# Encoder block and two multi-branch mixer layers over 256 tokens

A Trainium2 kernel in Tile, and a series of changes to it. Each change is traced through the code, then its result is given.

Weights stream in blocks through `_dma`, and `_split` turns each part into a rounded `hi` and a remainder `lo`, so that `mm3` forms a product from three matmuls. The generators `lin` and `lin_t` issue those matmuls into PSUM tiles and yield between groups; at each yield `drive` advances the active side generators, such as `attention` and `rglru`, by one step. Results of `lin` are consumed when `flush` empties `pend`, except a last pair with `fine`, which like `lin_t` calls `consume` directly, and work put off with `defer` is emitted by later calls of `tick`. Tiles of one tag share a fixed number of slots, and dependencies on a tile's earlier accesses in the code supply the semaphore waits, so a reader is ordered only behind writers emitted before it.

## The inputs

The reference program's inputs, by name, type and shape:

~~~text
x: float32 [1, 256, 1024]
mem: float32 [1, 256, 1024]
positions: int32 [1, 256]
norm_mix_g: float32 [1, 1024]
w_in: float32 [1, 1024, 2560]
conv_w: float32 [1, 4, 512]
conv_b: float32 [1, 512]
rg_a_w: float32 [1, 2, 8, 64, 64]
rg_a_b: float32 [1, 2, 8, 64]
rg_x_w: float32 [1, 2, 8, 64, 64]
rg_x_b: float32 [1, 2, 8, 64]
rg_lambda: float32 [1, 2, 512]
w_out: float32 [1, 1024, 1024]
norm_cross_g: float32 [1, 1024]
norm_mem_g: float32 [1, 1024]
w_cq: float32 [1, 1024, 512]
w_ck: float32 [1, 1024, 512]
w_cv: float32 [1, 1024, 512]
w_co: float32 [1, 512, 1024]
norm_mlp_g: float32 [1, 1024]
w_mlp_in: float32 [1, 1024, 4096]
w_mlp_out: float32 [1, 4096, 1024]
norm_final_g: float32 [1024]
ln_mix_2: float32 [2, 1024]
w_in_2: float32 [2, 1024, 6944]
mla_g_qa_2: float32 [2, 384]
mla_w_uq_2: float32 [2, 384, 384]
mla_g_kva_2: float32 [2, 128]
mla_w_ukv_2: float32 [2, 128, 512]
mla_g_qn_2: float32 [2, 96]
mla_g_kn_2: float32 [2, 96]
diff_g_qn_2: float32 [2, 32]
diff_g_kn_2: float32 [2, 32]
diff_lq1_2: float32 [2, 32]
diff_lk1_2: float32 [2, 32]
diff_lq2_2: float32 [2, 32]
diff_lk2_2: float32 [2, 32]
diff_g_sub_2: float32 [2, 64]
hgrn_lb_logits_2: float32 [2, 2, 256]
hgrn_g_on_2: float32 [2, 64]
w_branch_2: float32 [2, 4, 256, 1024]
w_out_2: float32 [2, 1024, 1024]
ln_ffn_2: float32 [2, 1024]
w_gate_up_2: float32 [2, 1024, 5632]
w_down_2: float32 [2, 2816, 1024]
~~~

## The kernel

This version passes the check below. Parts that the changes do not touch are left out, as marked.

~~~python
import math
from contextlib import ExitStack
import numpy as np
import concourse.bass as bass
import concourse.tile as tile
from concourse import mybir
from concourse._compat import with_exitstack
F32 = mybir.dt.float32
F32R = mybir.dt.float32r
BF16 = mybir.dt.bfloat16
I32 = mybir.dt.int32
U8 = mybir.dt.uint8
AF = mybir.ActivationFunctionType
OP = mybir.AluOpType
AX = mybir.AxisListType.X
PSUM = bass.MemoryType.PSUM
T = 256
D = 1024
KD = D // 128
EPS = 1e-6
FF2 = 2816
TB = 8
LAYERS = 2
BRANCHES = (1, 0, 2, 3)
G4 = 17
WARM = 36
HA = 200
HR = 100
HT = 0
HF = 0
HM = 100
HX = 0
HP = 0
H2 = 12
A0, A1 = 2, 4
X0, X1 = 1, 3
D0, D1 = 2, 3
M0, M1 = 1, 2
NL, NX = 3, 4
NW = 5
SB = 8
OFF = {}
_o = 0
for _n, _w in (("c_q", 384), ("c_kv", 128), ("k_rope", 32), ("fnet", 256), ("dq", 256), ("dk", 256),
               ("dv", 256), ("hq", 256), ("hi", 256), ("hff", 256), ("hfb", 256), ("hg", 256),
               ("gate", 4096)):
    OFF[_n] = (_o, _w)
    _o += _w
def _cols(name):
    o, w = OFF[name]
    return np.arange(o, o + w)
def _forget_cols():
    f, b = _cols("hff").reshape(4, 64), _cols("hfb").reshape(4, 64)
    return np.stack([f, b], 1).reshape(-1)
# ... lines 55 to 61 left out
    def f(key, idx, cols):
        p.append((key, idx, cols, "F"))
    def t(key, idx, cols):
        p.append((key, idx, cols, "T"))
# ... lines 66 to 109 left out
class Cols:
    def __init__(self):
        self.at, self.parts, self.n = {}, [], 0
    def add(self, name, a):
# ... lines 114 to 117 left out
    def array(self):
        return np.concatenate(self.parts, axis=1)
# ... lines 120 to 122 left out
def rep(v, n):
    return np.tile(np.asarray(v), n)
# ... lines 125 to 128 left out
def params(inp):
# ... lines 130 to 134 left out
    c.add("invf", np.tile((f32(10000.0) ** (-np.arange(32, dtype=f32) / f32(32))).astype(f32), 4))
# ... lines 136 to 170 left out
def constants():
# ... lines 172 to 174 left out
    c.add("sgn", np.tile(np.repeat([-1.0, 1.0], 32), 2))
    c.add("ssum", np.tile(np.eye(64), (2, 2)))
# ... lines 177 to 224 left out
def halves():
    z = []
    for li in range(7):
        b = 1 << li
        f = np.concatenate([np.zeros(b), np.ones(b)])
        z.append(np.concatenate([np.tile(f, (64, 1)), np.tile(1 - f, (64, 1))], 0))
    return np.concatenate(z, 1)
def bc(ap, shape):
    return ap.to_broadcast(shape)
class Kern:
    def __init__(self, ctx, tc, a, pcols, ccols, dbg=None, depth=5, ahead=2):
        self.tc, self.nc = tc, tc.nc
        self.a = a
        self.pc, (self.cc, self.cc2) = pcols, ccols
        self.dbg = dbg or {}
        self.depth, self.ahead = depth, ahead
        pool = lambda n, b, **k: ctx.enter_context(tc.tile_pool(name=n, bufs=b, **k))
        self.cst = pool("cst", 1)
        self.sw = pool("sw", 1)
        self.wp = pool("wp", 3)
        self.gp = pool("gp", 16)
        self.sp = pool("sp", 4)
        self.pl = pool("pl", NL, space=PSUM)
        self.px = pool("px", NX, space=PSUM)
        self.po = pool("po", 8 - NL - NX, space=PSUM)
        self.nblk = a["W"].shape[0]
        self.blk_dma = {}
        self.blk_split = {}
        self.nd = self.ns = 0
        self.ti = self.pi = 0
        self.parts = [(t, 4) for t in range(0, 32, 4)]
        self.parts += [(t, SB) for t in range(32, self.nblk * TB, SB)]
        self.deferred = []
        self.pend = []
        self.plan = []
        for key, idx, cols, kind in plan():
            self.plan.append((key, idx, len(cols), kind))
        self.seg = 0
    def g4(self, name, dt=F32, shape=None):
        return self.gp.tile(shape or [128, 4, T], dt, name=name, tag="g4", bufs=G4)
    def small(self, name, n, dt=F32):
        return self.sp.tile([128, n], dt, name=name, tag="small", bufs=24)
    def ps(self, name):
        return self.px.tile([128, 512], F32, name=name, tag="px")
    def pso(self, name):
        return self.po.tile([128, 512], F32, name=name, tag="po")
    def psl(self, name):
        return self.pl.tile([128, 512], F32, name=name, tag="pl")
    def C(self, name):
        o, n = self.cc.at[name]
        return self.ct[:, o:o + n]
    def G(self, name):
        o, n = self.pc.at[name]
        return self.pt[:, o:o + n]
    def dump(self, name, ap, lo=None):
        if name in self.dbg:
            if lo is not None:
# ... lines 282 to 285 left out
    def _dma(self):
        if self.nd >= self.nblk:
            return
        w = self.wp.tile([128, TB * 128], F32, name="w", tag="w", bufs=NW)
        if self.nd < 32 // TB:
            n = 512
            for i in range(TB // 4):
                k = TB // 4 * self.nd + i
                self.nc.sync.dma_start(self.h[:, k:k + 1], self.a["xT"][:, k:k + 1])
                self.nc.sync.dma_start(w[:, i * n:(i + 1) * n], self.a["W"][self.nd][:, i * n:(i + 1) * n])
        else:
            self.nc.sync.dma_start(w, self.a["W"][self.nd])
        self.blk_dma[self.nd] = w
        self.nd += 1
    def _split(self):
        t0, size = self.parts[self.ns]
        b, o = divmod(t0, TB)
        while self.nd < min(b + self.depth, self.nblk):
            self._dma()
        w = self.blk_dma[b][:, o * 128:(o + size) * 128]
        if o + size == TB:
            self.blk_dma.pop(b)
        hi = self.wp.tile([128, SB * 128], F32R, name="whi", tag="whi", bufs=4)[:, :size * 128]
        lo = self.wp.tile([128, SB * 128], F32R, name="wlo", tag="wlo", bufs=4)[:, :size * 128]
        self.nc.scalar.activation(hi, w, AF.Copy)
        self.nc.vector.tensor_tensor(lo, w, hi.bitcast(F32), op=OP.subtract)
        self.blk_split[self.ns] = (hi, lo)
        self.ns += 1
    def wtile(self, n=1):
        t0, size = self.parts[self.pi]
        while self.ns < min(self.pi + 1 + self.ahead, len(self.parts)):
            self._split()
        o = self.ti - t0
        assert o + n <= size
        hi, lo = self.blk_split[self.pi]
        self.ti += n
        if o + n == size:
            self.blk_split.pop(self.pi)
            self.pi += 1
        return hi[:, o * 128:(o + n) * 128], lo[:, o * 128:(o + n) * 128]
    def segment(self, key, idx, ncols, kind):
        assert self.plan[self.seg] == (key, idx, ncols, kind), (self.plan[self.seg], key, idx, ncols, kind)
        self.seg += 1
    def mm3(self, out, wh, wl, xh, xl, first, last, shared=False):
        mm = self.nc.tensor.matmul
        mm(out, wh, xh, start=first, stop=False, skip_group_check=shared)
        mm(out, wh, xl, start=False, stop=False, skip_group_check=shared)
        mm(out, wl, xh, start=False, stop=last, skip_group_check=shared)
    def split(self, hi, lo, src, scale=1.0):
        nc = self.nc
        nc.scalar.activation(hi, src, AF.Copy, scale=scale)
        if isinstance(scale, float) and scale == 1.0:
            nc.vector.tensor_tensor(lo, src, hi.bitcast(F32), op=OP.subtract)
        else:
            nc.vector.scalar_tensor_tensor(lo, src, scale, hi.bitcast(F32), op0=OP.mult, op1=OP.subtract)
    def rpow(self, name, src, n, mul, add):
        v = self.small("v", n)
        self.nc.vector.tensor_scalar(v, src, mul, add, op0=OP.mult, op1=OP.add)
        r = self.small(name, n)
        self.nc.gpsimd.tensor_tensor(r, v, self.mhalf[:, :n], op=OP.pow)
        return r
    def bcast(self, r, cols, name):
        out = self.ps(name).rearrange("p (c t) -> p c t", t=T)
        for i, s in enumerate(cols):
            for h in range(2):
                x = r[:, h, s]
                n = x.shape[1]
                if n == 1:
                    src = x.to_broadcast([128, 128])
                else:
                    src = self.sp.tile([128, n, 128 // n], F32, name="rep", tag="rep", bufs=4)
                    self.nc.vector.tensor_copy(src, x.rearrange("p (n o) -> p n o", o=1)
                                               .to_broadcast([128, n, 128 // n]))
                    src = src.rearrange("p n o -> p (n o)")
                self.nc.tensor.transpose(out[:, i, h * 128:h * 128 + 128], src, self.C("ident"))
        return out
    def token_sums(self, ps, squares):
        for h in range(2):
            for i, (s, e) in enumerate(squares):
                self.nc.tensor.matmul(ps[:, h], s[:, h * 128:h * 128 + 128], e,
                                      start=(i == 0), stop=(i == len(squares) - 1))
class Norm:
    def __init__(self, K, n=KD):
        self.K, self.n, self.k, self.filled = K, n, 0, 0
        self.acc = None
    def square(self, src, scale=None):
        K = self.K
        n = src.shape[1]
        o = self.filled % 2
        if o == 0:
            self.sq = K.h2("sq")
        assert o + n <= 2
        if scale is None:
            K.nc.scalar.activation(self.sq[:, o:o + n], src, AF.Square)
        else:
            for c in range(n):
                K.nc.scalar.activation(self.sq[:, o + c], src[:, c], AF.Square, scale=scale[:, c:c + 1])
        self.filled += n
        if self.filled % 2 == 0:
            sq = self.sq
            K.defer(lambda: self.add(sq))
    def add(self, sq):
        K = self.K
        self.k += 2
        if self.acc is None:
            self.acc = sq
        else:
            K.nc.gpsimd.tensor_tensor(self.acc, self.acc, sq, op=OP.add)
    def sums(self):
        K = self.K
        assert self.k == self.n
        st = K.ps("ss")[:, :2]
        for i in range(2):
            for h in range(2):
                K.nc.tensor.matmul(st[:, h:h + 1], self.acc[:, i, h * 128:h * 128 + 128],
                                   K.C("ones")[:, :1], start=(i == 0 and h == 0), stop=(i == 1 and h == 1),
                                   skip_group_check=True)
        return st
    def spread(self, r, name):
        K = self.K
        p = K.bcast(r.rearrange("p (h n) -> p h n", h=2), [slice(0, 1)], name + "p")
        b = K.sp.tile([128, T], F32, name=name + "b", tag="rb", bufs=3)
        K.nc.scalar.activation(b, p[:, 0, :], AF.Copy)
        return b
def run(gen):
    for _ in gen:
        pass
def interleave(filler, gens):
    gens = list(gens)
    fill = iter(filler)
    more = True
    while more or gens:
        if more:
            more = next(fill, StopIteration) is not StopIteration
        gens = [g for g in gens if next(g, StopIteration) is not StopIteration]
def advance(gens):
    return [g for g in gens if next(g, StopIteration) is not StopIteration]
def urgent(tc, gen, offset):
    if not offset:
        yield from gen
        return
    while True:
        with tc.high_priority(offset):
            if next(gen, StopIteration) is StopIteration:
                return
        yield
# ... lines 432 to 434 left out
class Body(Kern):
    def h2(self, name, dt=F32):
        return self.gp.tile([128, 2, T], dt, name=name, tag="h2", bufs=H2)
    def own(self, name, shape=None):
        return self.gp.tile(shape or [128, 2, T], F32, name=name, tag=name, bufs=1)
    def defer(self, f, n=1):
        while len(self.deferred) <= n:
            self.deferred.append([])
        self.deferred[n].append(f)
    def tick(self):
        if self.deferred:
            with self.tc.high_priority(HT):
                for f in self.deferred.pop(0):
                    f()
    def boundary(self):
        self.tick()
        self.flush()
    def flush(self):
        p, self.pend = self.pend, []
        with self.tc.high_priority(HF):
            for f, a in p:
                f(*a)
    def lin(self, key, idx, M, act, consume, K=KD, fine=False, half=False, m0=0):
        self.segment(key, idx, M * 128, "F")
        for m in range(0, M, 2):
            n = min(2, M - m)
            ps = self.psl("pl").rearrange("p (c t) -> p c t", c=2)
            one = fine and m + 2 >= M
            for c in range(n):
                for k in range(K):
                    wh, wl = self.wtile()
                    xh, xl = act(k)
                    self.mm3(ps[:, c, :], wh, wl, xh, xl, k == 0, k == K - 1)
                self.tick()
                if c == n - 1 or one:
                    self.flush()
                if one:
                    consume(m0 + m + c, ps[:, c:c + 1], 1)
                if half and c < n - 1:
                    yield
            if n == 1:
                self.tick()
            if not one:
                self.pend.append((consume, (m0 + m, ps[:, :n], n)))
            yield
    def lin_k(self, key, idx, M, act, consume, K=KD):
        self.segment(key, idx, M * 128, "T")
        ps = [self.ps("plk").rearrange("p (c t) -> p c t", c=2) for _ in range(M // 2)]
# ... lines 483 to 492 left out
        yield
    def lin_t(self, key, idx, ncols, act, consume, K=KD, steps=2):
        self.segment(key, idx, ncols, "T")
        ps = [self.psl("pl") for _ in range(2)]
        mm = self.nc.tensor.matmul
        for k in range(K):
            wh, wl = self.wtile(ncols // 128)
            xh, xl = act(k)
            for h in range(2):
                o = ps[h][:, :ncols]
                s = slice(h * 128, h * 128 + 128)
                mm(o, xh[:, s], wh, start=(k == 0), stop=False)
                mm(o, xh[:, s], wl, start=False, stop=False)
                mm(o, xl[:, s], wh, start=False, stop=(k == K - 1))
            if k % 2:
                self.boundary()
                if k < K - 1 and (k + 1) % (K // steps) == 0:
                    yield
        for h in range(2):
            consume(h, ps[h][:, :ncols])
        yield
    def drive(self, items):
        active = []
        for it in items:
            what, g = it if isinstance(it, tuple) else ("run", it)
            if what in ("start", "begin"):
                if what == "start":
                    self.flush()
                active.append(g)
            elif what == "need":
                self.flush()
                run(g)
            else:
                for _ in (g() if what == "lin" else g):
                    active = advance(active)
# ... lines 528 to 557 left out
    def transpose_p(self, p):
# ... lines 559 to 565 left out
        return s
    def swap(self, src, n):
        s = self.h2("sw")
        for b in range(0, 128, n):
            o = b ^ n
            self.nc.sync.dma_start(s[o:o + n], src[b:b + n])
        return s
    def square(self, src, name="sq"):
        s = self.h2(name)
        self.nc.scalar.activation(s, src, AF.Square)
        return s
    def setup(self):
        nc, a, cst = self.nc, self.a, self.cst
        self.h = cst.tile([128, KD, T], F32, name="h")
        self.pt = cst.tile([128, a["P"].shape[1]], F32, name="pt")
        self.ct = cst.tile([128, a["C"].shape[1]], F32, name="ct")
        self.mk = cst.tile([128, 896], U8, name="mk")
        self.xh = cst.tile([128, KD, T], F32R, name="xh")
        self.xl = cst.tile([128, KD, T], F32R, name="xl")
        z = cst.tile([128, 128], BF16, name="warm")
        nc.vector.memset(z, 0.0)
        wp = self.psl("warm")
        for _ in range(WARM):
            nc.tensor.matmul(wp[:, :128], z, z, start=True, stop=True)
        nc.scalar.activation(self.small("first", 1), z[:, :1], AF.Square)
        nc.sync.dma_start(self.pt, a["P"])
        for _ in range(32 // TB):
            self._dma()
        self.pos = cst.tile([128, 64], I32, name="pos")
        p = a["pos"]
        nc.gpsimd.dma_start(self.pos, bass.AP(tensor=p.tensor, offset=p.offset, ap=[[64, 4], [0, 32], [1, 64]]))
        nc.sync.dma_start(self.ct, a["C"])
        self.mhalf = cst.tile([128, 16], F32, name="mhalf")
        nc.gpsimd.memset(self.mhalf, -0.5)
    def setup_late(self):
        nc, a, cst = self.nc, self.a, self.cst
        self.gb = [self.g4(f"gb{i}", shape=[128, 8, 128]) for i in range(2)]
        for i in range(2):
            nc.gpsimd.memset(self.gb[i], 0.0)
            for s in range(2):
                nc.sync.dma_start(self.gb[i][64 * s:64 * s + 64, :, 64 * s:64 * s + 64],
                                    a["gw"][s, :, 8 * i:8 * i + 8])
        mf = self.g4("mf", shape=[128, 1024])
        o, n = self.cc2.at["masks"]
        nc.sync.dma_start(mf[:, :n], a["C2"][:, o:o + n])
        nc.gpsimd.tensor_copy(self.mk, mf[:, :n])
    def load_mem(self):
        self.mem = [self.g4(f"mem{i}") for i in range(2)]
        for i in range(2):
            self.nc.sync.dma_start(self.mem[i], self.a["memT"][:, 4 * i:4 * i + 4])
    def derived(self):
# ... lines 617 to 622 left out
        one = cst.tile([128, 8], F32, name="e_col")
# ... lines 624 to 647 left out
        sp = cst.tile([128, 8], F32, name="sp2")
        nc.vector.scalar_tensor_tensor(sp, lp, 2.0, mx, op0=OP.mult, op1=OP.add)
        self.sp1 = sp
        self.sp2 = cst.tile([128, 8], F32, name="sp22")
        nc.vector.tensor_scalar(self.sp2, sp, 2.0, None, op0=OP.mult)
        self.spm4 = cst.tile([128, 8], F32, name="spm4")
        nc.vector.tensor_scalar(self.spm4, sp, -4.0, None, op0=OP.mult)
        self.hb = cst.tile([128, 16], F32, name="hb")
        nc.vector.tensor_scalar(self.hb[:, :8], self.G("rg_a_b"), 0.5, None, op0=OP.mult)
        nc.vector.tensor_scalar(self.hb[:, 8:], self.G("rg_x_b"), 0.5, None, op0=OP.mult)
    def rope_tables(self):
# ... lines 659 to 673 left out
        MAGIC = 12582912.0
        def rnd(x, s):
            return ts(ts(x, s, MAGIC, OP.mult, OP.add), -MAGIC, 1.0, OP.add, OP.mult)
        def mul(x, s):
            return ts(x, s, 0.0, OP.mult, OP.add)
        C = (6.283203125, -1.7818063497543335e-05, 2.430837753308879e-10)
# ... lines 680 to 687 left out
        a = tt(a, mul(k1, 2.0 ** 8), OP.subtract)
        def turns(k, parts):
            w = mul(k, parts[0])
            w = tt(w, rnd(w, 1.0), OP.subtract)
# ... lines 692 to 707 left out
        sc = cst.tile([128, 2, 64], F32, name="sc")
        hp = cst.tile([128, 1], F32, name="hp")
        g.memset(hp, math.pi / 2)
        self.rope_sc, self.rope_arg = sc, (ab, a, hp)
        self.rope = cst.tile([128, 2, T], F32, name="rope")
    def rope_spread(self):
        nc = self.nc
        ab, a, hp = self.rope_arg
        nc.scalar.activation(self.rope_sc[:, 0], ab, AF.Sin, bias=hp, scale=-1.0)
        nc.scalar.activation(self.rope_sc[:, 1], a, AF.Sin)
        sel = self.gp.tile([128, 4, 128], F32, name="sel", tag="h2", bufs=H2)
        for q in range(4):
            nc.vector.tensor_copy(sel[:, q].rearrange("p (o f) -> p o f", o=4),
                                  self.C("ident")[:, 32 * q:32 * q + 32].rearrange("p (o f) -> p o f", o=1)
                                  .to_broadcast([128, 4, 32]))
        for i in range(2):
            p = self.ps("rsp")
            for q in range(4):
                nc.tensor.matmul(p[:, 64 * q:64 * q + 64], sel[:, q], self.rope_sc[:, i], start=True, stop=True)
            nc.scalar.activation(self.rope[:, i], p[:, :T], AF.Copy, scale=self.C("sgn") if i else 1.0)
    def prep(self, src, k0, norm, g, xh, xl, n):
        for k in range(k0, k0 + n):
            self.split(xh[:, k], xl[:, k], src[:, k], scale=g[:, k:k + 1])
        norm.square(src[:, k0:k0 + n])
    def act(self, xh, xl):
        return lambda k: (xh[:, k], xl[:, k])
    def norm_later(self, norm, name, width=D):
        out = {}
        def first():
            out["r"] = self.rpow(name + "r", norm.sums(), 2, 1.0 / width, EPS)
        def second():
            out["b"] = norm.spread(out["r"], name)
        self.defer(first, 2)
        self.defer(second, 3)
        return out
    def bT(self, b, c=2):
        return b.rearrange("p (o t) -> p o t", o=1).to_broadcast([128, c, T])
    def block1(self):
        nc = self.nc
        V = nc.vector
        self.setup()
        h = self.h
        n1 = Norm(self)
        for j in range(8):
            self.prep(h, j, n1, self.G("norm_mix_g"), self.xh, self.xl, 1)
        r1 = self.norm_later(n1, "n1")
        self.derived()
        self.rope_tables()
        x = self.act(self.xh, self.xl)
        mh = [self.g4(f"mh{i}", F32R) for i in range(2)]
        ml = [self.g4(f"ml{i}", F32R) for i in range(2)]
        rm = {}
        def mem_prep():
            nm = Norm(self)
            for j in range(4):
                m = self.mem[j // 2]
                o = 2 * (j % 2)
                sq = self.square(m[:, o:o + 2])
                for c in range(2):
                    k = 2 * j + c
                    self.split(mh[k // 4][:, k % 4], ml[k // 4][:, k % 4], m[:, k % 4],
                               scale=self.G("norm_mem_g")[:, k:k + 1])
                yield
                nm.add(sq)
            yield
            rm["r"] = self.rpow("mr", nm.sums(), 2, 1.0 / D, EPS)
            yield
            rm["b"] = nm.spread(rm["r"], "mb")
            yield
        ut = self.g4("ut")
        def c_u(k, ps, n):
            V.tensor_tensor(ut[:, k:k + n], ps, self.bT(r1["b"], n), op=OP.mult)
        run(self.lin_k("w_in", (0,), 4, x, c_u))
        self.setup_late()
        qr, kr = self.g4("qr"), self.g4("kr")
        def c_rope(dst):
            def f(k, ps, n):
                qe = self.h2("qe")
                V.tensor_tensor(qe, ps, self.bT(r1["b"]), op=OP.mult)
                sw = self.swap(qe, 32)
                def later():
                    V.tensor_tensor(qe, qe, self.bT(self.rope[:, 0]), op=OP.mult)
                    nc.gpsimd.tensor_tensor(sw, sw, self.bT(self.rope[:, 1]), op=OP.mult)
                    V.tensor_tensor(dst[:, k:k + 2], qe, sw, op=OP.add)
                self.defer(later)
            return f
        uc = self.g4("uc")
        def rglru():
# ... lines 796 to 840 left out
            yield
            for z, (tr, ti, s, e) in enumerate(pre):
                V.tensor_tensor(ti, ti, s, op=OP.mult)
                nc.gpsimd.tensor_scalar(e, e, -2.0, -1.0, op0=OP.mult, op1=OP.add)
                for k in range(4):
                    if z == 0:
                        V.tensor_tensor_scan(tr[:, k], e[:, k], ti[:, k], 0.0, OP.mult, OP.subtract)
                    else:
                        V.tensor_tensor_scan(tr[:, k, ::-1], e[:, k, ::-1], ti[:, k, ::-1], 0.0,
                                             OP.mult, OP.subtract)
                yield
            self.hh = pre[0][0]
            nc.gpsimd.tensor_tensor(self.hh, pre[0][0], pre[1][0], op=OP.add)
        rg = urgent(self.tc, rglru(), HR)
        def late():
            for _ in range(3):
                yield
            self.rope_spread()
            self.load_mem()
            yield
        yt = self.g4("yt")
        def c_y(k, ps, n):
            y = yt[:, k:k + 2]
            V.tensor_tensor(y, ps, self.bT(r1["b"]), op=OP.mult)
            w = self.h2("yw")
            nc.scalar.activation(w, y, AF.Square)
            nc.gpsimd.tensor_scalar(w, w, 0.044715, 1.0, op0=OP.mult, op1=OP.add)
            nc.gpsimd.tensor_tensor(w, w, y, op=OP.mult)
            nc.scalar.activation(w, w, AF.Tanh, scale=math.sqrt(2 / math.pi))
            V.scalar_tensor_tensor(y, w, 1.0, y, op0=OP.add, op1=OP.mult)
        vv = self.g4("vv", shape=[128, 2, 512])
        def c_v(half, ps):
            nc.scalar.activation(vv[:, half], ps, AF.Copy, scale=r1["r"][:, half:half + 1])
        mix_h = [self.g4(f"mxh{i}", F32R) for i in range(2)]
        mix_l = [self.g4(f"mxl{i}", F32R) for i in range(2)]
        lnc = self.h2("lnc")
        o, n = self.cc2.at["lnc"]
        nc.sync.dma_start(lnc.rearrange("p q t -> p (q t)"), self.a["C2"][:, o:o + n])
        def attention():
            live = {}
            po = None
            for s in range(8 + A1):
                if s < 8:
                    c, r0 = divmod(s, 2)
                    r = slice(64 * r0, 64 * r0 + 64)
                    ps = self.ps("sc").rearrange("p (q t) -> p q t", q=2)
                    for q in range(2):
                        nc.tensor.matmul(ps[:, q], qr[r, c, q * 128:q * 128 + 128], kr[r, c], start=True, stop=True)
                    live[s] = self.softmax(ps, 0.125, lnc)[0]
                if 0 <= s - A0 < 8:
                    live[s - A0] = self.transpose_p(live[s - A0])
                if 0 <= s - A1:
                    hd = s - A1
                    if hd % 4 == 0:
                        po = self.pso("po").rearrange("p (c t) -> p c t", c=2)
                    pt = live.pop(hd)
                    o = po[64 * (hd % 2):64 * (hd % 2) + 64, (hd // 2) % 2]
                    for k in range(2):
                        nc.tensor.matmul(o, vv[:, k, hd * 64:hd * 64 + 64], pt[:, k], start=(k == 0), stop=(k == 1))
                    if hd % 4 == 3:
                        i = 2 * (hd // 4)
                        self.split(mix_h[0][:, i:i + 2], mix_l[0][:, i:i + 2], po)
                yield
        def rec():
            for i in (0, 2):
                y = yt[:, i:i + 2]
                V.tensor_tensor(y, y, self.hh[:, i:i + 2], op=OP.mult)
                self.split(mix_h[1][:, i:i + 2], mix_l[1][:, i:i + 2], y, scale=0.5)
            yield
        ck = self.g4("ck")
        cv = self.g4("cv", shape=[128, 2, 512])
        mact = lambda k: (mh[k // 4][:, k % 4], ml[k // 4][:, k % 4])
        def c_ck(k, ps, n):
            V.tensor_tensor(ck[:, k:k + 2], ps, self.bT(rm["b"]), op=OP.mult)
        def c_cv(half, ps):
            nc.scalar.activation(cv[:, half], ps, AF.Copy, scale=rm["r"][:, half:half + 1])
        lw = lambda c: self.lin("w_in", (0,), 4, x, c, half=True)
        mp = urgent(self.tc, mem_prep(), HP)
        at = urgent(self.tc, attention(), HA)
        self.drive([("begin", late()), ("begin", rg), lw(c_rope(qr)), lw(c_rope(kr)),
                    self.lin_t("w_in", (0,), 512, x, c_v), ("begin", mp), ("start", at), lw(c_y),
                    self.lin("w_ck", (0,), 4, mact, c_ck, half=True), ("need", rg), ("need", at)])
        self.flush()
        run(rec())
        self.dump("mixh", mix_h[0], mix_l[0])
        self.dump("rech", mix_h[1], mix_l[1])
        n2 = Norm(self)
        xact = self.act(self.xh, self.xl)
        def residual(norm, g, scale=None, also=None):
            def f(k, ps, n):
                hs = h[:, k:k + n]
                if scale is None:
                    V.tensor_tensor(hs, ps, hs, op=OP.add)
                else:
                    t = self.h2("rs")[:, :n]
                    V.tensor_tensor(t, ps, self.bT(scale["b"], n), op=OP.mult)
                    V.tensor_tensor(hs, hs, t, op=OP.add)
                self.prep(h, k, norm, g, self.xh, self.xl, n)
                if also:
                    also[0].square(hs, also[1][:, k:k + n])
# ... lines 941 to 947 left out
        def c_cq(k, ps, n):
            V.tensor_tensor(cq[:, k:k + n], ps, self.bT(r2["b"], n), op=OP.mult)
# ... lines 950 to 994 left out
        gg = self.cst.tile([128, KD], F32, name="gg")
# ... lines 996 to 1001 left out
    def between(self, n4, n5):
        V, h = self.nc.vector, self.h
        out = {}
        def first():
            r4 = self.rpow("n4r", n4.sums(), 2, 1.0 / D, EPS)
            s = self.small("n5s", 2)
            V.tensor_tensor(s, n5.sums(), r4, op=OP.mult)
            V.tensor_tensor(s, s, r4, op=OP.mult)
            r5 = self.rpow("n5r", s, 2, 1.0 / D, EPS)
            out["r4"] = r4
            out["r"] = self.small("n45", 2)
            V.tensor_tensor(out["r"], r5, r4, op=OP.mult)
        def second():
            out["b"] = n4.spread(out["r"], "n45")
            out["b4"] = n4.spread(out["r4"], "n4")
# ... lines 1017 to 1024 left out
    def hgrn_bounds(self):
        V = self.nc.vector
# ... lines 1027 to 1031 left out
        self.cA = self.cst.tile([128, 2, 4], F32, name="cA")
        self.cB = self.cst.tile([128, 2, 4], F32, name="cB")
# ... lines 1034 to 1037 left out
        self.cN = self.cst.tile([128, 2, 4], F32, name="cN")
        V.tensor_scalar(self.cN, self.cB, -1.0, None, op0=OP.mult)
    def diff_lambdas(self):
# ... lines 1041 to 1052 left out
        ec = self.cst.tile([128, 4], F32, name="ec4")
        nc.gpsimd.memset(ec, math.e)
        nc.gpsimd.tensor_tensor(e, ec, sm, op=OP.pow)
        self.lam = self.cst.tile([128, 2], F32, name="lam")
# ... lines 1057 to 1060 left out
    def layer(self, l, rx, nxt):
        nc = self.nc
        V = nc.vector
# ... lines 1064 to 1091 left out
        ol = [self.g4(f"ol{i}", F32R) for i in range(2)]
        def out_split(n, src):
            i, o = divmod(2 * n, 4)
            self.split(oh[i][:, o:o + 2], ol[i][:, o:o + 2], src)
        def scaled(dst):
            def f(k, ps, n):
                V.tensor_tensor(dst[:, k:k + n], ps, self.bT(rx["b"], n), op=OP.mult)
            return f
# ... lines 1100 to 1106 left out
        tots = [self.sp.tile([128, 512 >> i], F32, name=f"tot{i}", tag=f"tot{i}", bufs=1) for i in range(2)]
# ... lines 1108 to 1125 left out
        def hgrn():
# ... lines 1127 to 1141 left out
            for li in range(7):
                B = 1 << li
# ... lines 1144 to 1189 left out
        def diff():
# ... lines 1191 to 1193 left out
            yield
            st = self.ps("dst")[:, :32].rearrange("p (w h n) -> p w h n", w=2, h=2)
            for w, s in enumerate((sq, sk)):
                for c in range(2):
                    self.token_sums(st[:, w, :, 4 * c:4 * c + 4], [(s[:, c], self.C("ind32"))])
            qs = self.rpow("dqs", st[:, 0].rearrange("p h n -> p (h n)"), 16, 1.0, 32 * EPS)
            rk = self.rpow("drk", st[:, 1].rearrange("p h n -> p (h n)"), 16, 1.0 / 32, EPS)
            rot = []
            for i, e in enumerate((dqe, dke)):
                t2 = sws[i]
                V.tensor_tensor(t2, t2, self.bT(dt[:, 2 * i + 1]), op=OP.mult)
                V.tensor_tensor(e, e, self.bT(dt[:, 2 * i]), op=OP.mult)
                V.tensor_tensor(e, e, t2, op=OP.add)
                yield
            qst, kst = [self.gp.tile([128, 8, T], F32R, name=n, tag="dst", bufs=2) for n in ("dqs8", "dks8")]
            def stack(dst, src, order):
                parts = [self.h2("dhi", F32R), self.h2("dlo", F32R)]
                self.split(*parts, src)
                for r0 in range(4):
                    for i, p in enumerate(order):
                        nc.sync.dma_start(dst[32 * i:32 * i + 32, r0::4].bitcast(F32),
                                          parts[p][32 * r0:32 * r0 + 32].bitcast(F32))
            stack(qst, dqe, (0, 1, 0))
            b = self.bcast(rk.rearrange("p (h n) -> p h n", h=2), [slice(0, 4), slice(4, 8)], "drb")
            V.tensor_tensor(dke, b, dke, op=OP.mult)
            stack(kst, dke, (0, 0, 1))
            yield
            qs = qs.rearrange("p (h n) -> p h n", h=2)
            live = {}
            po = self.pso("pod").rearrange("p (c t) -> p c t", c=2)
            for s in range(4 + D1):
                if s < 4:
                    pp = []
                    for i in range(2):
                        hh = 2 * s + i
                        ps = self.ps("sd").rearrange("p (q t) -> p q t", q=2)
                        for q in range(2):
                            nc.tensor.matmul(ps[:, q], qst[:96, hh, q * 128:q * 128 + 128], kst[:96, hh],
                                             start=True, stop=True)
                        pp.append(self.softmax(ps, qs[:, :, hh], normalize=False))
                    (p1, d1), (p2, d2) = pp
                    V.tensor_scalar(d2, d2, self.lam[:, l:l + 1], None, op0=OP.mult)
                    self.times(p2, d2)
                    for q in range(2):
                        V.scalar_tensor_tensor(p1[:, q], p1[:, q], d1[:, q:q + 1], p2[:, q],
                                               op0=OP.mult, op1=OP.subtract)
                    live[s] = p1
                if 0 <= s - D0 < 4:
                    live[s - D0] = self.transpose_p(live[s - D0])
                if 0 <= s - D1:
                    hd = s - D1
                    pt = live.pop(hd)
                    o = po[64 * (hd % 2):64 * (hd % 2) + 64, hd // 2]
                    for k in range(2):
# ... lines 1248 to 1251 left out
        ckv = self.sp.tile([128, T], F32, name="ckv", tag="ckv", bufs=1)
        kro = self.sp.tile([128, T], F32, name="kro", tag="kro", bufs=1)
        cq = self.g4("cqa", shape=[128, 3, T])
        def c_kv(j, ps, n):
            V.tensor_tensor(ckv, ps[:, 0], rx["b"], op=OP.mult)
        def c_kr(j, ps, n):
            V.tensor_tensor(kro, ps[:, 0], rx["b"], op=OP.mult)
        def mla():
            sk = self.h2("skv")
            nc.scalar.activation(sk[:, 0], ckv, AF.Square)
# ... lines 1262 to 1355 left out
        def c_vh(half, ps):
            nc.scalar.activation(vh[:, half], ps, AF.Copy, scale=rx["r"][:, half:half + 1])
        def c_fx(half, ps):
            nc.scalar.activation(fx[:, half], ps, AF.Copy, scale=rx["r"][:, half:half + 1])
        def fnet():
            dft = self.own("dft")
            o, _ = self.cc2.at["dft"]
            nc.sync.dma_start(dft.rearrange("p s n -> p (s n)"), self.a["C2"][:, o:o + 2 * T])
            pf = self.ps("pf").rearrange("p (c t) -> p c t", c=2)
            for c in range(2):
                for s in range(2):
                    nc.tensor.matmul(pf[:, c], fx[:, s, c * 128:c * 128 + 128], dft[:, s], start=(s == 0), stop=(s == 1))
            f = self.h2("fs")
            nc.scalar.activation(f, pf, AF.Copy)
            yield
            py = self.ps("py").rearrange("p (c t) -> p c t", c=2)
            for c in range(2):
                nc.tensor.matmul(py[:, c, :129], self.C("cd"), f[:, c, :129], start=True, stop=True)
                nc.tensor.matmul(py[:, c, 129:], self.C("sd"), f[:, c, 129:], start=True, stop=True)
            y = self.h2("fy")
            nc.scalar.activation(y, py, AF.Copy)
            yield
            z = self.h2("fz2")
            nc.gpsimd.tensor_copy(z[:, :, 0:129:128], y[:, :, 0:129:128])
            nc.gpsimd.tensor_tensor(z[:, :, 1:128], y[:, :, 1:128], y[:, :, 129:], op=OP.add)
            nc.gpsimd.tensor_tensor(z[:, :, 255:128:-1], y[:, :, 1:128], y[:, :, 129:], op=OP.subtract)
            out_split(1, z)
            yield
        L = (l,)
# ... lines 1385 to 1390 left out
            def f(k, ps, c):
                t = self.h2("gz")
                V.tensor_tensor(t, ps, self.bT(rx["b"]), op=OP.mult)
                i, o = divmod(k, 4)
                nc.scalar.activation(gates[n][i][:, o:o + 2], t, AF.Tanh, scale=0.5)
            return f
        mh, ml = [], []
        def c_merge(n, m):
            if n == BRANCHES[-1] and m == 0:
                mh.extend(self.g4(f"mgh{i}", F32R) for i in range(2))
                ml.extend(self.g4(f"mgl{i}", F32R) for i in range(2))
            def f(k, ps, c):
                i, o = divmod(k, 4)
                g, a = gates[n][i][:, o:o + c], acc[i][:, o:o + c]
                if n == BRANCHES[0]:
                    V.scalar_tensor_tensor(a, g, 1.0, ps, op0=OP.add, op1=OP.mult)
                else:
                    V.scalar_tensor_tensor(g, g, 1.0, ps, op0=OP.add, op1=OP.mult)
                    (V if n == BRANCHES[-1] else nc.gpsimd).tensor_tensor(a, a, g, op=OP.add)
                if n == BRANCHES[-1]:
                    self.split(mh[i][:, o:o + c], ml[i][:, o:o + c], a, scale=0.5)
            return f
        mixers = {n: urgent(self.tc, m, HM) for n, m in ((3, hgrn()), (2, diff()), (0, mla()), (1, fnet()))}
        items = [self.lin(k2, L, 4, x, c_forget), self.lin_t(k2, L, 256, x, c_fx), ("start", mixers[1]), self.lin(k2, L, 2, x, c_hq), ("start", mixers[3]),
                 self.lin(k2, L, 2, x, c_hg), self.lin(k2, L, 2, x, scaled(dqe)), self.lin(k2, L, 2, x, scaled(dke)),
                 ("start", mixers[2]),
                 self.lin(k2, L, 1, x, c_kv), self.lin(k2, L, 1, x, c_kr), self.lin(k2, L, 3, x, scaled(cq)),
                 ("start", mixers[0]),
                 self.lin_t(k2, L, 512, x, c_vh)]
        for n in BRANCHES:
            M = 8 if n != BRANCHES[-1] else 2
            for m in range(0, 8, M):
                items.append(("lin", lambda n=n, m=m, M=M: self.lin(k2, L, M, x, c_gate(n, m), m0=m)))
                items.append(("need", mixers[n]))
                items.append(("lin", lambda n=n, m=m, M=M: self.lin(
                    "w_branch_2", (l, n), M,
                    lambda k: (oh[n // 2][:, 2 * (n % 2) + k], ol[n // 2][:, 2 * (n % 2) + k]), c_merge(n, m),
                    K=2, m0=m)))
        self.drive(items)
# ... lines 1430 to 1466 left out
    def block2(self, n4, n5, out, stop=None):
# ... lines 1468 to 1471 left out
        for l in range(LAYERS):
            last = l == LAYERS - 1
            norm = None if last else Norm(self)
            def nxt(r6, last=last, norm=norm, l=l):
                if not last:
                    return self.residual(norm, self.G(f"ln_mix{l + 1}"), scale=r6)
                def f(k, ps, n):
                    t = self.h2("rs")[:, :n]
                    V.tensor_tensor(t, ps, self.bT(r6["b"], n), op=OP.mult)
                    V.tensor_tensor(t, t, h[:, k:k + n], op=OP.add)
                    self.nc.sync.dma_start(out[:, k:k + n], t)
# ... lines 1483 to 1491 left out
DBG = {}
# ... lines 1493 to 1496 left out
def emit(tc, a, pcols, ccols, out, dbg=None, stop=None):
    with ExitStack() as ctx:
        K = Body(ctx, tc, a, pcols, ccols, dbg)
        n4 = K.block1()
        if stop == 1:
            K.boundary()
            K.boundary()
            tc.nc.sync.dma_start(out, K.h)
            return
        K.block2(*n4, out, stop)
def pack(inp):
    pc, (cc, cc2) = params(inp), constants()
    arr = {
# ... lines 1510 to 1517 left out
        "S": np.ascontiguousarray(np.stack([small_weights(inp, l) for l in range(LAYERS)])),
        "lq": np.stack([np.asarray(inp[f"diff_{n}_2"]) for n in ("lq1", "lk1", "lq2", "lk2")], 1).reshape(1, -1),
    }
    return arr, pc, (cc, cc2)
def kernel(**inputs):
    import concourse.bacc as bacc
    from concourse.bass_utils import run_bass_kernel_spmd
    arr, pc, cc = pack(inputs)
    nc = bacc.Bacc("TRN2", target_bir_lowering=False, num_devices=1)
    arrays, a = {}, {}
    for name, x in arr.items():
        x = np.ascontiguousarray(x)
        arrays[f"in_{name}_dram"] = x
        a[name] = nc.dram_tensor(f"in_{name}_dram", x.shape, mybir.dt.from_np(x.dtype), kind="ExternalInput").ap()
    out = nc.dram_tensor("out_0_dram", (128, KD, T), F32, kind="ExternalOutput").ap()
    with tile.TileContext(nc, schedule_with_timeline_sim=True, auto_bufs=True) as tc:
        emit(tc, a, pc, cc, out)
    r = run_bass_kernel_spmd(nc, [arrays], core_ids=[0])
    y = np.asarray(r.results[0]["out_0_dram"])
    return np.ascontiguousarray(y.transpose(2, 1, 0).reshape(1, T, D))
~~~

## The check

Each version is built for the chip and then run in the instruction-level simulator with its race detector on. The run must end, and the outputs must be finite and agree with the reference within bounds. A version can fail by a data race (a PSUM bank conflict among them), a semaphore race, a deadlock, NaN or inf, wrong values, a read of memory that it has not written, or a refusal by the build. The simulator fills memory that was never written with NaN and refuses most reads of bytes that still belong to an earlier tile. Tile gives a tile its slot at its first write; tiles of one tag take their slots in the order in which the code first writes them, while other ready work may be reordered; a deadlock over slots is found when the kernel is built.

## Change 1, to the kernel above

This one passes the check and is taken as given; later changes start from it.

~~~diff
--- before.py
+++ after.py
@@ -22,19 +22,21 @@
 TB = 8
 LAYERS = 2
 BRANCHES = (1, 0, 2, 3)
-G4 = 17
+G4 = 16
 WARM = 36
 HA = 200
+HN = 400
+POOL = range(6, 20, 3)
 HR = 100
 HT = 0
 HF = 0
-HM = 100
+HM = (100, 100, 100, 100)
 HX = 0
 HP = 0
 H2 = 12
 A0, A1 = 2, 4
 X0, X1 = 1, 3
-D0, D1 = 2, 3
+D0, D1 = 2, 4
 M0, M1 = 1, 2
 NL, NX = 3, 4
 NW = 5
@@ -308,7 +310,8 @@
         hi = self.wp.tile([128, SB * 128], F32R, name="whi", tag="whi", bufs=4)[:, :size * 128]
         lo = self.wp.tile([128, SB * 128], F32R, name="wlo", tag="wlo", bufs=4)[:, :size * 128]
         self.nc.scalar.activation(hi, w, AF.Copy)
-        self.nc.vector.tensor_tensor(lo, w, hi.bitcast(F32), op=OP.subtract)
+        eng = self.nc.gpsimd if t0 // TB in POOL else self.nc.vector
+        eng.tensor_tensor(lo, w, hi.bitcast(F32), op=OP.subtract)
         self.blk_split[self.ns] = (hi, lo)
         self.ns += 1
     def wtile(self, n=1):
@@ -365,8 +368,9 @@
                 self.nc.tensor.matmul(ps[:, h], s[:, h * 128:h * 128 + 128], e,
                                       start=(i == 0), stop=(i == len(squares) - 1))
 class Norm:
-    def __init__(self, K, n=KD):
+    def __init__(self, K, n=KD, eng=None):
         self.K, self.n, self.k, self.filled = K, n, 0, 0
+        self.eng = eng or K.nc.gpsimd
         self.acc = None
     def square(self, src, scale=None):
         K = self.K
@@ -390,16 +394,15 @@
         if self.acc is None:
             self.acc = sq
         else:
-            K.nc.gpsimd.tensor_tensor(self.acc, self.acc, sq, op=OP.add)
+            self.eng.tensor_tensor(self.acc, self.acc, sq, op=OP.add)
+        if self.k == self.n:
+            a = self.acc
+            self.eng.tensor_tensor(a[:, 0], a[:, 0], a[:, 1], op=OP.add)
     def sums(self):
         K = self.K
         assert self.k == self.n
         st = K.ps("ss")[:, :2]
-        for i in range(2):
-            for h in range(2):
-                K.nc.tensor.matmul(st[:, h:h + 1], self.acc[:, i, h * 128:h * 128 + 128],
-                                   K.C("ones")[:, :1], start=(i == 0 and h == 0), stop=(i == 1 and h == 1),
-                                   skip_group_check=True)
+        K.token_sums(st.rearrange("p (h n) -> p h n", h=2), [(self.acc[:, 0], K.C("ones")[:, :1])])
         return st
     def spread(self, r, name):
         K = self.K
@@ -731,14 +734,17 @@
         norm.square(src[:, k0:k0 + n])
     def act(self, xh, xl):
         return lambda k: (xh[:, k], xl[:, k])
-    def norm_later(self, norm, name, width=D):
+    def norm_later(self, norm, name, at=2, width=D):
         out = {}
         def first():
             out["r"] = self.rpow(name + "r", norm.sums(), 2, 1.0 / width, EPS)
         def second():
             out["b"] = norm.spread(out["r"], name)
-        self.defer(first, 2)
-        self.defer(second, 3)
+        def ahead(f):
+            with self.tc.high_priority(HN):
+                f()
+        self.defer(lambda: ahead(first), at)
+        self.defer(lambda: ahead(second), at + 1)
         return out
     def bT(self, b, c=2):
         return b.rearrange("p (o t) -> p o t", o=1).to_broadcast([128, c, T])
@@ -747,10 +753,10 @@
         V = nc.vector
         self.setup()
         h = self.h
-        n1 = Norm(self)
+        n1 = Norm(self, eng=V)
         for j in range(8):
             self.prep(h, j, n1, self.G("norm_mix_g"), self.xh, self.xl, 1)
-        r1 = self.norm_later(n1, "n1")
+        r1 = self.norm_later(n1, "n1", 1)
         self.derived()
         self.rope_tables()
         x = self.act(self.xh, self.xl)
@@ -853,10 +859,10 @@
             nc.gpsimd.tensor_tensor(self.hh, pre[0][0], pre[1][0], op=OP.add)
         rg = urgent(self.tc, rglru(), HR)
         def late():
+            self.load_mem()
             for _ in range(3):
                 yield
             self.rope_spread()
-            self.load_mem()
             yield
         yt = self.g4("yt")
         def c_y(k, ps, n):
@@ -877,6 +883,7 @@
         o, n = self.cc2.at["lnc"]
         nc.sync.dma_start(lnc.rearrange("p q t -> p (q t)"), self.a["C2"][:, o:o + n])
         def attention():
+            yield
             live = {}
             po = None
             for s in range(8 + A1):
@@ -917,8 +924,8 @@
         lw = lambda c: self.lin("w_in", (0,), 4, x, c, half=True)
         mp = urgent(self.tc, mem_prep(), HP)
         at = urgent(self.tc, attention(), HA)
-        self.drive([("begin", late()), ("begin", rg), lw(c_rope(qr)), lw(c_rope(kr)),
-                    self.lin_t("w_in", (0,), 512, x, c_v), ("begin", mp), ("start", at), lw(c_y),
+        self.drive([("begin", late()), ("begin", rg), lw(c_rope(qr)), ("begin", mp), lw(c_rope(kr)),
+                    ("start", at), self.lin_t("w_in", (0,), 512, x, c_v, steps=4), lw(c_y),
                     self.lin("w_ck", (0,), 4, mact, c_ck, half=True), ("need", rg), ("need", at)])
         self.flush()
         run(rec())
@@ -1410,7 +1417,7 @@
                 if n == BRANCHES[-1]:
                     self.split(mh[i][:, o:o + c], ml[i][:, o:o + c], a, scale=0.5)
             return f
-        mixers = {n: urgent(self.tc, m, HM) for n, m in ((3, hgrn()), (2, diff()), (0, mla()), (1, fnet()))}
+        mixers = {n: urgent(self.tc, m, HM[n]) for n, m in ((3, hgrn()), (2, diff()), (0, mla()), (1, fnet()))}
         items = [self.lin(k2, L, 4, x, c_forget), self.lin_t(k2, L, 256, x, c_fx), ("start", mixers[1]), self.lin(k2, L, 2, x, c_hq), ("start", mixers[3]),
                  self.lin(k2, L, 2, x, c_hg), self.lin(k2, L, 2, x, scaled(dqe)), self.lin(k2, L, 2, x, scaled(dke)),
                  ("start", mixers[2]),
~~~

## Change 2, on top of change 1

~~~diff
--- before.py
+++ after.py
@@ -394,15 +394,16 @@
         if self.acc is None:
             self.acc = sq
         else:
-            self.eng.tensor_tensor(self.acc, self.acc, sq, op=OP.add)
-        if self.k == self.n:
-            a = self.acc
-            self.eng.tensor_tensor(a[:, 0], a[:, 0], a[:, 1], op=OP.add)
+            K.nc.gpsimd.tensor_tensor(self.acc, self.acc, sq, op=OP.add)
     def sums(self):
         K = self.K
         assert self.k == self.n
         st = K.ps("ss")[:, :2]
-        K.token_sums(st.rearrange("p (h n) -> p h n", h=2), [(self.acc[:, 0], K.C("ones")[:, :1])])
+        for i in range(2):
+            for h in range(2):
+                K.nc.tensor.matmul(st[:, h:h + 1], self.acc[:, i, h * 128:h * 128 + 128],
+                                   K.C("ones")[:, :1], start=(i == 0 and h == 0), stop=(i == 1 and h == 1),
+                                   skip_group_check=True)
         return st
     def spread(self, r, name):
         K = self.K
~~~

The change removes the final fold of acc's two halves, puts Norm's additions on GPSIMD for every norm, and forms the token sums with four matmuls into two columns of st. Two things are to be checked: whether the single start flag lets each column of st sum exactly its two products, and whether every addition into self.acc precedes the matmuls that read both halves.

`st` lies in one `px` tile of 512 fp32 words, which is one PSUM bank. The matmuls are emitted as (i, h) = (0, 0), (0, 1), (1, 0), (1, 1), and only the first has `start`. The Trainium skill's PSUM page says that a start clears the written bits of the whole bank over the quadrants written, and that later matmuls overwrite where a bit is clear and add where it is set. All 128 partitions are cleared once, and accesses to one bank of a tile are kept in code order. (0, 0) fills column 0, (0, 1) overwrites column 1, and (1, 0) and (1, 1) each add to their own column. Each column holds exactly two products.

`add` raises `self.k` by 2, and `sums` asserts `self.k == self.n` with n = 8 by default, so four `add` calls precede the matmuls in the code: one sets `acc`, three add to it. For `n1`, the four sit in `deferred[1]` before `norm_later` appends `first` there. In `mem_prep`, four `nm.add(sq)` precede `nm.sums()`. Each GPSIMD addition writes both halves of an SBUF tile, and the tracked dependency makes the matmuls wait for the last one.

Verdict: it passes the check.

Result: the version passed the check.

## Change 3, on top of change 1

~~~diff
--- before.py
+++ after.py
@@ -883,7 +883,6 @@
         o, n = self.cc2.at["lnc"]
         nc.sync.dma_start(lnc.rearrange("p q t -> p (q t)"), self.a["C2"][:, o:o + n])
         def attention():
-            yield
             live = {}
             po = None
             for s in range(8 + A1):
@@ -1212,18 +1211,8 @@
                 V.tensor_tensor(e, e, self.bT(dt[:, 2 * i]), op=OP.mult)
                 V.tensor_tensor(e, e, t2, op=OP.add)
                 yield
-            qst, kst = [self.gp.tile([128, 8, T], F32R, name=n, tag="dst", bufs=2) for n in ("dqs8", "dks8")]
-            def stack(dst, src, order):
-                parts = [self.h2("dhi", F32R), self.h2("dlo", F32R)]
-                self.split(*parts, src)
-                for r0 in range(4):
-                    for i, p in enumerate(order):
-                        nc.sync.dma_start(dst[32 * i:32 * i + 32, r0::4].bitcast(F32),
-                                          parts[p][32 * r0:32 * r0 + 32].bitcast(F32))
-            stack(qst, dqe, (0, 1, 0))
             b = self.bcast(rk.rearrange("p (h n) -> p h n", h=2), [slice(0, 4), slice(4, 8)], "drb")
             V.tensor_tensor(dke, b, dke, op=OP.mult)
-            stack(kst, dke, (0, 0, 1))
             yield
             qs = qs.rearrange("p (h n) -> p h n", h=2)
             live = {}
@@ -1233,9 +1222,11 @@
                     pp = []
                     for i in range(2):
                         hh = 2 * s + i
+                        c, r0 = divmod(hh, 4)
+                        r = slice(32 * r0, 32 * r0 + 32)
                         ps = self.ps("sd").rearrange("p (q t) -> p q t", q=2)
                         for q in range(2):
-                            nc.tensor.matmul(ps[:, q], qst[:96, hh, q * 128:q * 128 + 128], kst[:96, hh],
+                            nc.tensor.matmul(ps[:, q], dqe[r, c, q * 128:q * 128 + 128], dke[r, c],
                                              start=True, stop=True)
                         pp.append(self.softmax(ps, qs[:, :, hh], normalize=False))
                     (p1, d1), (p2, d2) = pp
@@ -1417,7 +1408,7 @@
                 if n == BRANCHES[-1]:
                     self.split(mh[i][:, o:o + c], ml[i][:, o:o + c], a, scale=0.5)
             return f
-        mixers = {n: urgent(self.tc, m, HM[n]) for n, m in ((3, hgrn()), (2, diff()), (0, mla()), (1, fnet()))}
+        mixers = {3: hgrn(), 2: diff(), 0: mla(), 1: fnet()}
         items = [self.lin(k2, L, 4, x, c_forget), self.lin_t(k2, L, 256, x, c_fx), ("start", mixers[1]), self.lin(k2, L, 2, x, c_hq), ("start", mixers[3]),
                  self.lin(k2, L, 2, x, c_hg), self.lin(k2, L, 2, x, scaled(dqe)), self.lin(k2, L, 2, x, scaled(dke)),
                  ("start", mixers[2]),
@@ -1537,7 +1528,7 @@
         arrays[f"in_{name}_dram"] = x
         a[name] = nc.dram_tensor(f"in_{name}_dram", x.shape, mybir.dt.from_np(x.dtype), kind="ExternalInput").ap()
     out = nc.dram_tensor("out_0_dram", (128, KD, T), F32, kind="ExternalOutput").ap()
-    with tile.TileContext(nc, schedule_with_timeline_sim=True, auto_bufs=True) as tc:
+    with tile.TileContext(nc, schedule_with_timeline_sim=True) as tc:
         emit(tc, a, pc, cc, out)
     r = run_bass_kernel_spmd(nc, [arrays], core_ids=[0])
     y = np.asarray(r.results[0]["out_0_dram"])
~~~

The change drops attention's opening yield, feeds diff's score matmuls from 32-partition slices of dqe and dke instead of stacked splits, and removes urgent from the mixers and auto_bufs from TileContext. Two things are to be checked: whether kr[:, 0] is written by c_rope's later before attention's first score matmul, and whether dqe[r, c] and dke[r, c] are legal operands holding the right head.

`lw(c_rope(kr))` ticks four times. Its first pair is consumed by the `flush` after the fourth tick, and `self.defer(later)` puts the write of `kr[:, 0:2]` in `deferred[1]`, to run at the second tick from there. `("start", at)` flushes the other pair into the same list without a tick. `lin_t` with `steps=4` ticks once at k = 1 and yields; `drive` then advances `at`. With no opening yield, that advance emits s = 0, whose matmul reads `kr[r, c]` with c = 0. `later` is emitted only by the tick at k = 3.

So the matmul has no earlier writer of `kr` to wait for. The printed code of `block1`, with `setup_late` and `load_mem`, makes 21 `g4` tiles for 16 slots, so bytes that `kr` has not yet written in its slot can still belong to an earlier tile; the simulator refuses such a read, and bytes never written at all hold NaN.

The other place is sound: `divmod(hh, 4)` gives the c and r0 that `stack` mapped to `r0::4`, and both operands start at 32·r0, a legal row group. The fault is the early read of `kr`.

Verdict: it reads memory that it has not written, or goes out of bounds.

Result: the version read memory that it had not written, or went out of bounds.

~~~text
RuntimeError: Attempt to read data for sbuf tensor kr_480 (id: 100) accessed memory that's potentially conflicting with
  - gb0_468 (line 266, 
~~~

## Change 4, on top of change 1

~~~diff
--- before.py
+++ after.py
@@ -883,7 +883,6 @@
         o, n = self.cc2.at["lnc"]
         nc.sync.dma_start(lnc.rearrange("p q t -> p (q t)"), self.a["C2"][:, o:o + n])
         def attention():
-            yield
             live = {}
             po = None
             for s in range(8 + A1):
~~~

The change removes the yield at the top of attention, so each of its steps is emitted one advance of drive earlier. Two things are to be checked: whether c_v has written vv before the step of attention that multiplies it into po, and whether the later functions deferred by c_rope have written the slices of qr and kr before the score matmuls that read them.

`lin_t` with K = 8 and `steps=4` yields after k = 1, 3 and 5, then once more after `consume` has called `c_v` for both halves. Without its own first yield, `attention` emits s = 0, 1, 2 at the first three and s = 3 at the fourth. `vv` is first read when `0 <= s - A1`, at s = 4, during `lw(c_y)`. That place holds.

For `qr`, the two `later` functions are emitted at the second and fourth ticks of `lw(c_rope(kr))`, so `qr` is complete. For `kr`, the first pair is flushed after that fourth tick and the second by `("start", at)`; both `later` functions land in `deferred[1]` and need two more ticks. The advance after k = 1 comes after only one. It emits the s = 0 matmul on `kr[r, c]`, c = 0, while the writes follow at k = 3.

No writer of `kr` precedes that matmul in the code, so no wait holds it back. It reads bytes of `kr` that nothing has written, and on a chip the scores would be formed from them.

Verdict: it reads memory that it has not written, or goes out of bounds.

Result: the version read memory that it had not written, or went out of bounds.

~~~text
RuntimeError: Attempt to read data for sbuf tensor kr_480 (id: 100) accessed memory that's uninitialized
~~~
